# A change to a kernel

A Trainium2 kernel in raw Bass. Each change is traced through the code before it is run; then its result is given, and at the end why.

## The inputs

From the reference program:

~~~python
D_MODEL = 1024
BATCH = 1
SEQ = 256
DEPTH = 1
HEAD_DIM = 64
N_HEADS = D_MODEL // HEAD_DIM
N_HEADS_MOBA = N_HEADS // 2
N_HEADS_DIL = N_HEADS - N_HEADS_MOBA
MOBA_BLOCK = 256
MOBA_TOPK = 3
Q_BLOCK = 128
DILATED_BRANCHES = ((128, 1), (512, 4), (2048, 16))
D_FF = ((8 * D_MODEL // 3 + 255) // 256) * 256
ROPE_THETA = 10000.0
RMS_EPS = 1e-6
NEG_INF = -1e30
ATTN_SCALE = 1.0 / math.sqrt(HEAD_DIM)
kernel_name = "hybrid_moba_dilated_parallel_heads"
_drawn_inputs = setup_inputs
def setup_inputs(seed: int = 0) -> dict:
    key = jax.random.key(seed)
    ks = jax.random.split(key, 12)
    f32 = jnp.float32
    x = jax.random.normal(ks[0], (BATCH, SEQ, D_MODEL), f32)
    attn_norm = 1.0 + 0.02 * jax.random.normal(ks[1], (D_MODEL,), f32)
    w_in = jax.random.normal(ks[2], (D_MODEL, 3 * D_MODEL), f32) * D_MODEL ** -0.5
    moba_out_norm = 1.0 + 0.02 * jax.random.normal(ks[3], (N_HEADS_MOBA * HEAD_DIM,), f32)
    dil_out_norm = 1.0 + 0.02 * jax.random.normal(ks[4], (N_HEADS_DIL * HEAD_DIM,), f32)
    w_out = jax.random.normal(ks[5], (D_MODEL, D_MODEL), f32) * D_MODEL ** -0.5
    ffn_norm = 1.0 + 0.02 * jax.random.normal(ks[6], (D_MODEL,), f32)
    w_gate = jax.random.normal(ks[7], (D_MODEL, D_FF), f32) * D_MODEL ** -0.5
    w_up = jax.random.normal(ks[8], (D_MODEL, D_FF), f32) * D_MODEL ** -0.5
    w_down = jax.random.normal(ks[9], (D_FF, D_MODEL), f32) * D_FF ** -0.5
    final_norm = 1.0 + 0.02 * jax.random.normal(ks[10], (D_MODEL,), f32)
    return {"x": x, "attn_norm": attn_norm, "w_in": w_in,
            "moba_out_norm": moba_out_norm, "dil_out_norm": dil_out_norm,
            "w_out": w_out, "ffn_norm": ffn_norm, "w_gate": w_gate,
            "w_up": w_up, "w_down": w_down, "final_norm": final_norm}
def setup_inputs(seed=0):
    import zlib
    import numpy as np
    out = dict(_drawn_inputs(seed))
    spreads = {}
    factors = {'moba_out_norm': 5.565, 'dil_out_norm': 5.325, 'ffn_norm': 4.907, 'final_norm': 2.935}
    for name, (base, spread) in spreads.items():
        noise = np.random.default_rng([zlib.crc32(name.encode()), seed]).standard_normal(out[name].shape)
        drawn = base * np.exp(spread * noise) if base else spread * noise
        out[name] = __import__('jax').numpy.asarray(drawn.astype(out[name].dtype))
    for name, factor in factors.items():
        out[name] = (out[name] * factor).astype(out[name].dtype)
    return out
~~~

## The kernel

This version passes the check below. Parts that the changes do not touch are left out, as marked.

~~~python
import concourse.bass as bass
from concourse import mybir
from contextlib import ExitStack
SEQ, D_MODEL, HEAD_DIM, D_FF = 256, 1024, 64, 2816
EPS = 1e-6
MEAN_SCALE = D_MODEL ** -0.5
P = 128
SH = SEQ // P
KT = D_MODEL // P
NB = 512
GW = D_MODEL // 2
GH = GW // HEAD_DIM
HPAIRS = GH // 2
WARM = 8
SINGLES = KT
RING = 12
QUAD = 4
NQ = RING // QUAD
FC = 256
NCH = D_FF // FC
FT = FC // P
QKV_BLOCKS = 6 * KT
# ... lines 23 to 29 left out
OUT_BLOCKS = KT * D_MODEL // NB
GU_BLOCKS = KT
DOWN_BLOCKS = FT * D_MODEL // NB
STEP_BLOCKS = GU_BLOCKS + DOWN_BLOCKS
FFN0 = QKV_BLOCKS + OUT_BLOCKS
STEP1 = FFN0 + GU_BLOCKS
LAG_HI, LAG_LO = 2, 4
BLOCKS = FFN0 + NCH * STEP_BLOCKS
PAIRS = BLOCKS // 2
G_PAIRS = GU_BLOCKS // 2
STEP1_PAIR = STEP1 // 2
HR = STEP1 // RING
EARLY_HI = (RING + QUAD) // 2
TURN_BANK = (4, 5), (4, 6)
VALUE_BANK = 7, 6
SCORE_BANKS = (4, 5), (4, 5), (6, 7)
NH = NB // 2
SC_TILES = 6
RAW_B12, RAW_B11, RAW_B21, RAW_B22, RAW_P, RAW_Q, RAW_R, RAW_S = range(8)
# ... lines 49 to 58 stand in the diff
GU_BANK = 4
GU_FIRST = (4, 5), (6, 7)
COLUMNS = (0, 0), (0, 1), (1, 0), (1, 1), (0, 2), (1, 2)
QKV_AT = {gw: n for n, gw in enumerate(COLUMNS)}
SQUARES, LANDINGS = 3, 6
ROOM = (LANDINGS + SQUARES) * NB + 2 * D_MODEL
DRAW = ROOM - 8 * NB
SQ = 32
JS = P // SQ
# ... lines 68 to 168 left out
def build(nc, x, first, weights, final_norm, table, out):
# ... lines 170 to 172 left out
    with ctx:
        def sb(name, shape, dt=f32):
            return ctx.enter_context(nc.sbuf_tensor(name, shape, dt))
        def sem(name):
            return ctx.enter_context(nc.semaphore(name))
        front = sb("front", [P, FRONT_W])
        raw = sb("raw", [P, RING, NB])
        w_hi = sb("w_hi", [P, RING, NB], f32r)
        w_lo = sb("w_lo", [P, RING, NB], f32r)
# ... lines 182 to 185 left out
        h_hi = sb("h_hi", [P, 2, 8, P], f32r)
        h_lo = sb("h_lo", [P, 2, 8, P], f32r)
        xs = sb("xs", [P, SH, D_MODEL])
# ... lines 189 to 210 left out
        ssq = sb("ssq", [P, 10])
        ssq2 = sb("ssq2", [P, 10])
# ... lines 213 to 219 left out
        turned_sums = nc.dram_tensor("turned_sums", (2 * SH, SQ, P), f32, kind="Internal")
# ... lines 221 to 225 left out
        h_sums = room[:, 2 * NB:3 * NB].rearrange("p (x i b) -> p x i b", x=4, b=SQ)
        up = room[:, 3 * NB:4 * NB].rearrange("p (s f) -> p s f", s=SH)
        part_p1, part_u, part_w, part_v = probs[:, 1, :], probs[:, 2, :], probs[:, 3, :], room[:, 4 * NB:5 * NB]
        down_raw = room[:, DRAW:ROOM].rearrange("p (b n) -> p b n", n=NB)
        down_hi = o_hi[:].rearrange("p a s -> p (a s)").rearrange("p (b n) -> p b n", n=NB)
# ... lines 231 to 248 stand in the diff
            if c % 2 == 0:
                return tuple(w[:, QUAD + k:QUAD + k + n, :] for w in (w_hi, w_lo))
            if k < QUAD:
                return tuple(w[:, k:k + n, :] for w in (w_hi, w_lo))
            return tuple(w[:, k - QUAD:k - QUAD + n, :] for w in (more_hi, more_lo))
# ... lines 254 to 268 left out
        bank = [ctx.enter_context(nc.psum_tensor(f"bank{i}", [P, NB], f32)) for i in range(8)]
        placed = h_turned.rearrange("p i (x b) -> p x i b", b=SQ)
# ... lines 271 to 273 left out
        raw_full = [sem(f"raw_full{i}") for i in range(RING // 2)]
# ... lines 275 to 284 left out
        hi_ready = sem("hi_ready")
        lo_ready = sem("lo_ready")
# ... lines 287 to 322 left out
        res_done = sem("res_done")
        gu_done = sem("gu_done")
# ... lines 325 to 329 left out
        ht_hi = sem("ht_hi")
        ht_lo = sem("ht_lo")
# ... lines 332 to 334 left out
        in_down = sem("in_down")
        w_sum = sem("w_sum")
        down_hi_ready = sem("down_hi_ready")
        down_lo_ready = sem("down_lo_ready")
        down_done = sem("down_done")
        part_done = sem("part_done")
        p1_copied = sem("p1_copied")
        combined = sem("combined")
        combined_pool = sem("combined_pool")
        end_done = sem("end_done")
        ms_end = sem("ms_end")
        gained = sem("gained")
        fin_ready = sem("fin_ready")
        fin_dve = sem("fin_dve")
        out_sent = sem("out_sent")
        RSTD_ORDER = ["attn", "o0", "o1", "ffn", "final"]
        rstd_count = {n: i + 1 for i, n in enumerate(RSTD_ORDER)}
        block = ctx.enter_context(nc.Block())
        def place(T, i):
            return landed[:, T % LANDINGS, i, :], p_squares[i * SQ:(i + 1) * SQ, T % SQUARES, :, :]
        @block.sync
        def _(sp):
            def pair(q, pos, h):
                first = 2 * h
                sp.dma_start(raw[:, pos * QUAD + first:pos * QUAD + first + 2, :].rearrange("p b n -> p (b n)"),
                             weights[bass.ds(q - FIRST_QUADS, 1), :, first * NB:(first + 2) * NB]
                             .rearrange("q p n -> (q p) n")).then_inc(raw_full[2 * pos + h], 16)
            word = 0
            for i, to in enumerate(first_dst):
                words = P * to.shape[1]
                sp.dma_start(to, first[word:word + words].rearrange("(p n) -> p n", p=P)).then_inc(in_first[i], 16)
# ... lines 366 to 369 left out
            for h in range(2):
                sp.wait_ge(lo_ready, h + 1)
                pair(NQ, 0, h)
            for s in range(SH):
                sp.dma_start(xs[:, s, :], x[0, s * P:(s + 1) * P, :]).then_inc(in_x[s], 16)
            for pos in range(1, NQ):
                for h in range(2):
                    sp.wait_ge(lo_ready, 2 * pos + h + 1)
# ... lines 378 to 464 left out
        def _(pe):
            def three_pass(dst, a_hi, a_lo, slot, first, last):
                return three_products(dst, a_hi, a_lo, w_hi[:, slot, :], w_lo[:, slot, :], first, last)
            def three_products(dst, a_hi, a_lo, w1, w2, first, last):
                pe.matmul(dst, a_hi, w1, start=first, stop=False)
                pe.matmul(dst, a_hi, w2, start=False, stop=False)
                return pe.matmul(dst, a_lo, w1, start=False, stop=last)
            def x_turn(j):
                dst = bank[4 + j]
# ... lines 474 to 479 left out
            def item(it):
# ... lines 481 to 495 left out
                elif kind == "score":
# ... lines 497 to 500 left out
                    done = (g * 3 + u) * 2
# ... lines 502 to 506 left out
                    for i in range(NB // keys):
                        for r in range(2):
                            head = attention_tile(2 * u + r)[1][i]
                            rows = slice(64 * r, 64 * r + 64)
                            dst = bank[SCORE_BANKS[u][r]][:, i * keys:(i + 1) * keys]
# ... lines 512 to 521 left out
                elif kind == "values":
# ... lines 523 to 534 left out
                    for i in range(NB // keys):
                        for b in range(kb):
                            for r in range(2):
                                T, head = g * SC_TILES + 2 * u + r, attention_tile(2 * u + r)[1][i]
                                x = i * kb + b
                                dst = bank[VALUE_BANK[half]][64 * r:64 * r + 64, head // 2 * P:(head // 2 + 1) * P]
# ... lines 541 to 572 left out
            def qkv_block(i):
# ... lines 574 to 585 left out
                for s in range(SH):
                    cols = slice(s * P, (s + 1) * P)
# ... lines 588 to 590 left out
            def out_block(i, s):
# ... lines 592 to 602 left out
                k, cols = g * 4 + kk, slice(s * P, (s + 1) * P)
# ... lines 604 to 619 left out
            def gate_up(c, k, s):
                cols = slice(s * P, (s + 1) * P)
                w1, w2 = gate_up_at(c, k, 1)
                dst = gate_up_bank(c, s)
                ins = three_products(dst[:], x_hi[:, k, cols], x_lo[:, k, cols], w1[:, 0, :], w2[:, 0, :],
                                     k == 0, k == KT - 1)
                if k == KT - 1:
                    ins.then_inc(gu_done, 1)
            def gate_up_half(c, s, h):
                for k in range(QUAD * h, QUAD * h + QUAD):
                    if s == 0 and k % 2 == 0:
                        pe.wait_ge(lo_ready, STEP1_PAIR + (c - 1) * G_PAIRS + k // 2 + 1)
                    gate_up(c, k, s)
# ... lines 633 to 639 stand in the diff
                    pe.wait_ge(down_lo_ready, parts_made(c, part))
# ... lines 641 to 646 stand in the diff
                if c == 0:
                    pe.wait_ge(evacuated, 4)
                hi, lo = second_forms_at(c)
# ... lines 650 to 655 stand in the diff
                pe.wait_ge(evacuated, 2 * NCH)
                for t in range(FT):
                    for s in range(SH):
                        ins = pe.transpose(bank[GU_BANK][:, (t * SH + s) * P:(t * SH + s + 1) * P],
# ... lines 660 to 700 stand in the diff
                        pe.wait_ge(lo_ready, FFN0 // 2 + k // 2 + 1)
                    pe.wait_ge(xt_lo, KT + k + 1)
                if k == 0 and s == 1:
# ... lines 704 to 706 left out
            for k in range(QUAD):
# ... lines 708 to 712 left out
            for s in range(SH):
                for k in range(QUAD, KT):
# ... lines 715 to 718 left out
            pe.wait_ge(res_done, 8)
            def step(c):
                pe.wait_ge(evacuated, 2 * c if c > 2 else 1)
# ... lines 722 to 731 stand in the diff
        @block.scalar
        def _(act):
            act.wait_ge(warm_ready, 1)
            act.activation(warm_out[:, 0:1], warm[:, 0:1], ACT.Exp)
            def ring_loads(p):
                return 16 * (p // (RING // 2) + (0 if p % (RING // 2) < SINGLES // 2 else 1))
            def split_hi(slot, pos, loads, done):
                act.wait_ge(raw_full[pos], loads)
                if done is not None:
                    act.wait_ge(blk_done, done)
                act.activation(w_hi[:, slot:slot + 2, :], raw[:, slot:slot + 2, :], ACT.Copy).then_inc(hi_ready, 1)
            def split_single(b):
                act.wait_ge(in_first[w_load[b]], 16)
                act.activation(w_hi[:, b, :], first_w[b], ACT.Copy).then_inc(hi_ready if b % 2 else hi_single, 1)
            def split_pair(p):
                split_hi(2 * p % RING, p % (RING // 2), ring_loads(p), 2 * p - 10 if p >= RING // 2 else None)
# ... lines 748 to 754 left out
            def sum_squares(src, width, dst, scale=1.0):
# ... lines 756 to 758 left out
                act.activation(junk[:, 0:width], src, ACT.Square, scale=scale,
                               accum_out=dst).then_inc(sq_done, 1)
# ... lines 761 to 783 left out
            def item(it):
# ... lines 785 to 798 left out
                elif kind == "turn":
# ... lines 800 to 803 left out
                    src = bank[TURN_BANK[qk_i][s]][:].rearrange("p (h s) -> p h s", h=HPAIRS)
                    scale = 1.0 if qk_i else HEAD_DIM ** -0.5
                    if s == 0:
                        act.activation(qkT_first[:, qk_i, :, :], src, ACT.Copy, scale=scale).then_inc(qk_first, 1)
                        act.wait_ge(qk_first, 2 * g + qk_i + 1)
                        src, scale = qkT_first[:, qk_i, :, :], 1.0
# ... lines 810 to 850 left out
            def gate_up_hi(c, j):
                p = STEP1_PAIR + (c - 1) * G_PAIRS + j
                act.wait_ge(raw_full[j], ring_loads(STEP1_PAIR + j) + 16 * (c - 1))
                if c == 1:
                    act.wait_ge(blk_done, FFN0)
                else:
                    act.wait_ge(gu_done, 2 * c - 2)
                act.activation(gate_up_at(c, 2 * j, 2)[0], raw[:, 2 * j:2 * j + 2, :], ACT.Copy).then_inc(hi_ready, 1)
            def evacuate(c, s):
                if c == 0 and s == 0:
                    act.wait_ge(rstd_ready, rstd_count["ffn"])
                    act.wait_ge(valued, SC_TILES)
                act.wait_ge(gu_done, 2 * c + s + 1)
                if c:
                    act.wait_ge(hid_ready, SH * (c - 1) + s + 1)
                src = gate_up_bank(c, s)
                act.activation(silu[:, s, :], src[:, 0:FC], ACT.Silu, scale=rstd[:, 6 + s:7 + s])
                act.activation(up[:, s, :], src[:, FC:2 * FC], ACT.Copy,
                               scale=rstd[:, 6 + s:7 + s]).then_inc(evacuated, 1)
            def hidden_hi(c):
# ... lines 871 to 878 stand in the diff
                               h_sums, ACT.Copy).then_inc(ht_hi, 1)
            def down_first_hi(c, part):
                if part:
                    act.wait_ge(w_sum, 3 * c + 1)
                else:
                    act.wait_ge(in_down, 16 * c + 16)
# ... lines 885 to 910 stand in the diff
                               ACT.Copy).then_inc(last_hi, 1)
            gate_up_hi(1, 1)
            item(("ffnturn", 2))
            item(("ffnturn", 3))
            gate_up_hi(1, 2)
            residual_squares(1)
            act.activation(warm_out[:, 1:2], warm[:, 0:1], ACT.Silu)
            gate_up_hi(1, 3)
            evacuate(0, 0)
            evacuate(0, 1)
            act.dma_start(gain_out, final_norm.partition_broadcast(P)).then_inc(in_gout, 16)
            gate_up_hi(2, 0)
            gate_up_hi(2, 1)
            down_first_hi(0, 0)
            gate_up_hi(2, 2)
            hidden_hi(0)
            gate_up_hi(2, 3)
            down_first_hi(0, 1)
            evacuate(1, 0)
            hidden_sums_hi(0)
            evacuate(1, 1)
            gate_up_hi(3, 0)
            gate_up_hi(3, 1)
            gate_up_hi(3, 2)
            evacuate(2, 0)
            hidden_hi(1)
            hidden_sums_hi(1)
            down_second_hi(0)
            gate_up_hi(3, 3)
            evacuate(2, 1)
            def step(c):
# ... lines 942 to 979 stand in the diff
                sum_squares(xs[:, s, cols], cols.stop - cols.start, dst[:, 8 + s:9 + s], MEAN_SCALE)
            def finish(n):
                act.wait_ge(rstd_ready, rstd_count["final"])
                act.wait_ge(gained, n + 1)
                act.activation(normed[:, 0, n, :], normed[:, 0, n, :], ACT.Copy,
# ... lines 985 to 995 stand in the diff
            act.dma_start(out[0, P:2 * P, 0:NB], normed[:, 1, 0, :]).then_inc(out_sent, 16)
        @block.vector
        def _(dve):
            dve.memset(warm[:], 0.0).then_inc(warm_ready, 1)
            dve.memset(rsums[:], 1.0).then_inc(inverted, 1)
            def split_lo(slot, ready):
                dve.wait_ge(hi_ready, ready)
                dve.tensor_tensor(w_lo[:, slot:slot + 2, :], raw[:, slot:slot + 2, :],
                                  w_hi[:, slot:slot + 2, :].bitcast(f32), ALU.subtract).then_inc(lo_ready, 1)
            def split_pair(p):
                split_lo(2 * p % RING, p + 1)
            def ffn_turn(n):
                dve.wait_ge(xt_hi, KT - 1 + 2 * n + 2)
                for a in range(2):
                    k = 2 * n + a
                    dve.scalar_tensor_tensor(x_lo[:, k, :], bank[4 + n][:, a * SEQ:(a + 1) * SEQ],
                                             gain[:, G_FFN + k:G_FFN + k + 1], x_hi[:, k, :].bitcast(f32),
                                             ALU.mult, ALU.subtract).then_inc(xt_lo, 1)
            def first_lo(k):
# ... lines 1015 to 1017 left out
                dve.scalar_tensor_tensor(x_lo[:, k, :], first_x[k], gain[:, G_ATTN + k:G_ATTN + k + 1],
                                         x_hi[:, k, :].bitcast(f32), ALU.mult, ALU.subtract).then_inc(xt_lo, 1)
            dve.wait_ge(in_first[0], 16)
            dve.tensor_scalar(x_hi[:, 0, :], first_x[0], first_gain[:, G_ATTN:G_ATTN + 1], None, ALU.mult).then_inc(x0_hi, 1)
            for b in range(SINGLES):
                if QKV_ORDER[b][0] == 0:
                    first_lo(QKV_ORDER[b][1])
                dve.wait_ge(*((hi_ready, b // 2 + 1) if b % 2 else (hi_single, b // 2 + 1)))
# ... lines 1026 to 1029 left out
            def rotate(g, w, s):
                n = g * 4 + w * 2 + s
                j = QKV_AT[g, w]
                src = bank[2 * (j % 2) + s][:].rearrange("p (h d) -> p h d", h=GH)
# ... lines 1034 to 1053 left out
            def item(it):
# ... lines 1055 to 1063 left out
                elif kind == "turn":
                    _, g, qk_i, s = it
                    at = (slice(None), qk_i, slice(None), slice(s * P, (s + 1) * P))
# ... lines 1067 to 1119 left out
                elif kind == "olo":
                    _, g, s = it
                    dve.wait_ge(ot_hi, g * 2 + s + 1)
                    for k in range(KT // 2):
                        col = G_MIX + 4 * g + k
                        at = (slice(None), g * 4 + k, slice(s * P, (s + 1) * P))
# ... lines 1126 to 1128 left out
                elif kind == "residual":
                    g, n = it[1] // 2, it[1] % 2
                    dve.wait_ge(blk_done, QKV_BLOCKS + 8 * g + 4 * n + 4)
                    for s in range(SH):
# ... lines 1133 to 1135 left out
                        cols = xs[:, s, n * NB:(n + 1) * NB]
# ... lines 1137 to 1145 left out
            def gate_up_lo(c, j):
                dve.wait_ge(hi_ready, STEP1_PAIR + (c - 1) * G_PAIRS + j + 1)
                hi, lo = gate_up_at(c, 2 * j, 2)
                dve.tensor_tensor(lo, raw[:, 2 * j:2 * j + 2, :], hi.bitcast(f32), ALU.subtract).then_inc(lo_ready, 1)
            def multiply(c, s):
                dve.wait_ge(evacuated, 2 * c + s + 1)
                dve.tensor_tensor(hid[:, s, :], up[:, s, :], silu[:, s, :], ALU.mult).then_inc(hid_ready, 1)
            def turn_squares(c, s):
# ... lines 1154 to 1158 left out
                dve.transpose(turned_out[:, s, :, :],
                              hid[:, s, :].rearrange("p (x a) -> p x a", a=SQ)).then_inc(hid_turned, 1)
            def hidden_sums(c):
                dve.wait_ge(in_h, (c + 1) * 16 * JS)
                dve.tensor_tensor(h_sums[:, 0:2, :, :], placed[:, X_A21, :, :].unsqueeze(1).to_broadcast([P, 2, JS, SQ]),
                                  placed[:, X_A11:X_A22 + 1, :, :], ALU.subtract).then_inc(h_sum, 1)
                dve.wait_ge(h_sum, 3 * c + 1)
                dve.tensor_tensor(h_sums[:, H_F - H_G, :, :], placed[:, X_A11, :, :], h_sums[:, H_E - H_G, :, :],
                                  ALU.subtract).then_inc(h_sum, 1)
                dve.wait_ge(h_sum, 3 * c + 2)
                dve.tensor_tensor(h_sums[:, H_H - H_G, :, :], placed[:, X_A12, :, :], h_sums[:, H_F - H_G, :, :],
# ... lines 1170 to 1175 stand in the diff
                    hi, lo = (h[:, c % 2, x:x + n, :].rearrange("p x (i b) -> p x i b", b=SQ) for h in (h_hi, h_lo))
                    dve.tensor_tensor(lo, src, hi.bitcast(f32), ALU.subtract).then_inc(ht_lo, 1)
            def down_sums(c):
                dve.wait_ge(in_down, 16 * c + 16)
                if c:
                    dve.wait_ge(down_lo_ready, parts_made(c - 1, 2))
                dve.tensor_tensor(down_raw[:, RAW_P:RAW_Q + 1, :], down_raw[:, RAW_B11:RAW_B22 + 1:2, :],
                                  down_raw[:, RAW_B12, :].unsqueeze(1).to_broadcast([P, 2, NB]), ALU.add).then_inc(w_sum, 1)
                dve.wait_ge(w_sum, 3 * c + 1)
                dve.tensor_tensor(down_raw[:, RAW_R, :], down_raw[:, RAW_P, :], down_raw[:, RAW_B22, :],
                                  ALU.add).then_inc(w_sum, 1)
                dve.wait_ge(w_sum, 3 * c + 2)
                dve.tensor_tensor(down_raw[:, RAW_S, :], down_raw[:, RAW_R, :], down_raw[:, RAW_B21, :],
                                  ALU.add).then_inc(w_sum, 1)
            def down_first_lo(c, part):
                dve.wait_ge(down_hi_ready, parts_made(c, part))
                at, to = FORMS_A[2 * part], slice(2 * part, 2 * part + 2)
                dve.tensor_tensor(down_lo[:, to, :], down_raw[:, at:at + 2, :], down_hi[:, to, :].bitcast(f32),
                                  ALU.subtract).then_inc(down_lo_ready, 1)
            def down_second_lo(c):
                dve.wait_ge(down_hi_ready, parts_made(c, 2))
# ... lines 1197 to 1211 stand in the diff
                dve.tensor_tensor(lo, bank[GU_BANK][:], hi.bitcast(f32), ALU.subtract).then_inc(last_lo, 1)
            gate_up_lo(1, 0)
            item(("ffnturn", 2))
            item(("ffnturn", 3))
# ... lines 1216 to 1218 left out
            for s in range(SH):
                multiply(0, s)
# ... lines 1221 to 1223 left out
            down_sums(0)
            gate_up_lo(2, 2)
            down_first_lo(0, 0)
# ... lines 1227 to 1246 left out
            def step(c):
                if c == 3:
                    down_first_lo(1, 0)
                    down_first_lo(1, 1)
                gate_up_lo(c + 1, 0)
                if c > 3:
                    down_first_lo(c - 2, 0)
                    down_first_lo(c - 2, 1)
                gate_up_lo(c + 1, 1)
                hidden_sums(c - 1)
                gate_up_lo(c + 1, 2)
                multiply(c, 0)
                turn_squares(c, 0)
                hidden_lo(c - 1)
                gate_up_lo(c + 1, 3)
                down_second_lo(c - 2)
# ... lines 1263 to 1304 stand in the diff
                dve.wait_ge(res_done, done)
# ... lines 1306 to 1336 stand in the diff
        def _(pool):
            pool.memset(ones[:], 1.0).then_inc(consts_ready, 1)
            pool.memset(neg_half[:], -0.5).then_inc(consts_ready, 1)
            pool.wait_ge(consts_ready, 2)
# ... lines 1341 to 1347 left out
            def inverse_rms(cols, width, squares):
                pool.wait_ge(sq_done, squares)
                c = slice(*cols)
                link(pool.tensor_scalar(msq[:, c], ssq[:, c], 1.0 / width, EPS, ALU.mult, ALU.add))
                pool.tensor_tensor(rstd[:, c], msq[:, c], neg_half[:, c], ALU.pow).then_inc(rstd_ready, 1)
            def inverse_rms_of_parts(cols, first, second):
                c = slice(*cols)
                pool.wait_ge(sq_done, first)
# ... lines 1356 to 1360 left out
            def add_squares(n):
# ... lines 1362 to 1364 left out
                link(pool.tensor_tensor(o_halves, o_squares[:, 0:SEQ], o_squares[:, SEQ:GW], ALU.add))
                pool.tensor_tensor(o_sums[:, n % 2, :], o_halves[:, 0:P], o_halves[:, P:SEQ],
                                   ALU.add).then_inc(o_added, 1)
            def inverse_rms_of_o(g):
                c = slice(2 + 2 * g, 4 + 2 * g)
                pool.wait_ge(o_msq, g + 1)
                pool.tensor_tensor(rstd[:, c], msq[:, c], neg_half[:, c], ALU.pow).then_inc(rstd_ready, 1)
            for g in range(2):
                add_squares(2 * g)
                add_squares(2 * g + 1)
# ... lines 1375 to 1383 stand in the diff
            pool.tensor_tensor(rstd[:, 9:10], ms[:, 1:2], neg_half[:, 9:10], ALU.pow).then_inc(rstd_ready, 1)
def kernel(**inputs):
    import numpy as np
    import concourse.bacc as bacc
# ... lines 1388 to 1390 left out
    table[:, C_KEYS:C_KEYS + P] = np.eye(P).reshape(P, SQ, JS).transpose(0, 2, 1).reshape(P, P)
# ... lines 1392 to 1425 left out
    def gate_up(c):
        cols = np.arange(c * FC, (c + 1) * FC)
        if c < NCH - 1:
            cols = cols.reshape(FT, SQ, JS).transpose(2, 0, 1).reshape(-1)
# ... lines 1430 to 1441 left out
    first = np.concatenate([np.concatenate([x_turned[k] for k in row_blocks] + [qkv[b] for b in blocks]
# ... lines 1443 to 1453 left out
~~~

## The check

Each version is built for the chip and then run in the instruction-level simulator with its race detector on. The run must end, and the outputs must be finite and agree with the reference within bounds. A version can fail by a data race, a semaphore race, a deadlock, NaN or inf, wrong values, a read of memory that it has not written, or a refusal by the build. The simulator fills memory that was never written with NaN and refuses most reads of bytes that still belong to an earlier tile.

## Change 1, to the kernel above

~~~diff
--- before.py
+++ after.py
@@ -49,10 +49,11 @@
 H_A11, H_A22, H_A12, H_G, H_E, H_F, H_H = range(7)
 X_A21, X_A11, X_A22, X_A12 = range(4)
 FORMS_A, FORMS_B = range(RAW_B11, RAW_P + 1), range(RAW_Q, RAW_S + 1)
-LAST_FORMED = NCH - 2
+LAST_FORMED = NCH - 3
+UNITS_AT = {(0, 0): X_A21, (0, 1): X_A22, (1, 0): X_A11, (1, 1): X_A12}
+BLOCK_AT = {(0, 0): RAW_B11, (0, 1): RAW_B12, (1, 0): RAW_B21, (1, 1): RAW_B22}
 def parts_made(c, part):
-    order = (0, 1, 2) if c < LAST_FORMED else (0, 2, 1)
-    return 3 * c + order.index(part) + 1
+    return 3 * c + part + 1
 PRODUCTS = {1: (H_A11, RAW_B11), 2: (H_A12, RAW_B21), 3: (H_H, RAW_B22), 4: (H_A22, RAW_S),
             5: (H_E, RAW_P), 6: (H_F, RAW_R), 7: (H_G, RAW_Q)}
 PRODUCT_BANK = {1: 0, 2: 1, 5: 2, 3: 3, 7: 6, 6: 7, 4: 5}
@@ -231,18 +232,8 @@
         down_lo = o_lo[:].rearrange("p a s -> p (a s)").rearrange("p (b n) -> p b n", n=NB)
         more_hi = qkT_hi[:].rearrange("p a h s -> p (a h s)").rearrange("p (b n) -> p b n", n=NB)
         more_lo = qkT_lo[:].rearrange("p a h s -> p (a h s)").rearrange("p (b n) -> p b n", n=NB)
-        def last_parts(j):
-            if j == 0:
-                return w_hi[:, 3, :], w_lo[:, 3, :]
-            if j == 1:
-                return more_hi[:, 3, :], more_lo[:, 3, :]
-            return w_hi[:, j + 2, :], w_lo[:, j + 2, :]
         def second_forms_at(c):
-            if c < LAST_FORMED - 1:
-                return down_hi, down_lo
-            if c < LAST_FORMED:
-                return w_hi[:, 0:QUAD, :], w_lo[:, 0:QUAD, :]
-            return more_hi, more_lo
+            return (down_hi, down_lo) if c < LAST_FORMED else (w_hi[:, 0:QUAD, :], w_lo[:, 0:QUAD, :])
         def gate_up_bank(c, s):
             return bank[GU_FIRST[c][s] if c < 2 else GU_BANK]
         def gate_up_at(c, k, n):
@@ -633,7 +624,7 @@
             def product(c, n, w1, w2):
                 h, _ = PRODUCTS[n]
                 return three_products(bank[PRODUCT_BANK[n]][:], h_hi[:, c % 2, h, :], h_lo[:, c % 2, h, :], w1, w2,
-                                      c == 0, c == NCH - 2 and n not in (2, 3, 4))
+                                      c == 0, c == LAST_FORMED and n not in (2, 4))
             def down_first(c):
                 pe.wait_ge(ht_lo, 2 * c + 2)
                 for part, order in enumerate(((1, 2), (5, 3))):
@@ -641,6 +632,8 @@
                     for n in order:
                         at = PRODUCTS[n][1] - FORMS_A[0]
                         ins = product(c, n, down_hi[:, at, :], down_lo[:, at, :])
+                        if c == LAST_FORMED and n in (1, 5):
+                            ins.then_inc(part_done, 1)
                 ins.then_inc(down_done, 1)
             def down_second(c):
                 pe.wait_ge(down_lo_ready, parts_made(c, 2))
@@ -650,6 +643,8 @@
                 for n in (7, 6, 4):
                     at = PRODUCTS[n][1] - FORMS_B[0]
                     ins = product(c, n, hi[:, at, :], lo[:, at, :])
+                    if c == LAST_FORMED and n in (7, 6):
+                        ins.then_inc(part_done, 1)
                 ins.then_inc(down_done, 1)
             def turn_last_hidden():
                 pe.wait_ge(hid_ready, SH * NCH)
@@ -660,41 +655,33 @@
                                            hid[:, s, t * P:(t + 1) * P], ident)
                 ins.then_inc(ht_pe, 1)
             def last_downs():
-                c = LAST_FORMED
-                pe.wait_ge(down_lo_ready, parts_made(c, 2))
-                pe.wait_ge(ht_lo, 2 * c + 2)
-                for n in (6, 7):
-                    at = PRODUCTS[n][1] - FORMS_B[0]
-                    product(c, n, more_hi[:, at, :], more_lo[:, at, :]).then_inc(part_done, 1)
-                pe.wait_ge(down_lo_ready, parts_made(c, 1))
-                for n in (1, 5):
-                    at = PRODUCTS[n][1] - FORMS_A[0]
-                    product(c, n, down_hi[:, at, :], down_lo[:, at, :]).then_inc(part_done, 1)
+                def plain(dst, h, x, hi, lo, j, cols, first, last):
+                    return three_products(dst[:, cols], h_hi[:, h, x, :], h_lo[:, h, x, :], hi[:, j, cols], lo[:, j, cols],
+                                          first, last)
+                whole, left, right = slice(0, NB), slice(0, NH), slice(NH, NB)
+                def ninth(dst, s, n, cols, first=True):
+                    for t in range(FT):
+                        plain(dst, 1, UNITS_AT[s, t], more_hi, more_lo, BLOCK_AT[t, n], cols, first and t == 0, False)
+                def tenth(dst, s, n, cols):
+                    for t in range(FT):
+                        ins = plain(dst, 0, t * SH + s, down_hi, down_lo, 2 * t + n, cols, False, t == FT - 1)
+                    ins.then_inc(end_done, 1)
+                pe.wait_ge(lo_ready, STEP1_PAIR + (NCH - 1) * G_PAIRS + 2)
+                pe.wait_ge(ht_lo, 2 * LAST_FORMED + 3)
+                ninth(bank[PRODUCT_BANK[4]], 0, 0, whole, False)
+                pe.wait_ge(combined, 3)
+                ninth(bank[PRODUCT_BANK[6]], 0, 1, whole)
                 turn_last_hidden()
-                for n in (2, 3):
-                    at = PRODUCTS[n][1] - FORMS_A[0]
-                    product(c, n, down_hi[:, at, :], down_lo[:, at, :])
-                at = PRODUCTS[4][1] - FORMS_B[0]
-                product(c, 4, more_hi[:, at, :], more_lo[:, at, :])
-                pe.wait_ge(lo_ready, STEP1_PAIR + (NCH - 1) * G_PAIRS + 3)
+                ninth(bank[PRODUCT_BANK[2]], 1, 0, whole, False)
+                ninth(bank[PRODUCT_BANK[3]], 1, 1, left)
+                ninth(bank[PRODUCT_BANK[1]], 1, 1, right)
+                pe.wait_ge(lo_ready, STEP1_PAIR + (NCH - 1) * G_PAIRS + 4)
                 pe.wait_ge(last_lo, 1)
-                def plain(dst, t, s, n, cols, first, last):
-                    x = t * SH + s
-                    return three_products(dst[:, cols], h_hi[:, 0, x, :], h_lo[:, 0, x, :],
-                                          *(part[:, cols] for part in last_parts(2 * t + n)), first, last)
-                whole = slice(0, NB)
-                for s, n, to in ((0, 0, PRODUCT_BANK[4]), (0, 1, GU_BANK), (1, 0, PRODUCT_BANK[2])):
-                    for t in range(FT):
-                        ins = plain(bank[to], t, s, n, whole, to == GU_BANK and t == 0, t == FT - 1)
-                    ins.then_inc(end_done, 1)
-                for t in range(FT):
-                    ins = plain(bank[PRODUCT_BANK[3]], t, 1, 1, slice(0, NH), False, t == FT - 1)
-                ins.then_inc(end_done, 1)
-                pe.wait_ge(p1_copied, 1)
-                pe.wait_ge(combined, 5)
-                for t in range(FT):
-                    ins = plain(bank[PRODUCT_BANK[1]], t, 1, 1, slice(NH, NB), t == 0, t == FT - 1)
-                ins.then_inc(end_done, 1)
+                tenth(bank[PRODUCT_BANK[4]], 0, 0, whole)
+                tenth(bank[PRODUCT_BANK[6]], 0, 1, whole)
+                tenth(bank[PRODUCT_BANK[2]], 1, 0, whole)
+                tenth(bank[PRODUCT_BANK[3]], 1, 1, left)
+                tenth(bank[PRODUCT_BANK[1]], 1, 1, right)
             def first_chunk(k, s):
                 if s == 0:
                     if k % 2 == 0:
@@ -722,10 +709,13 @@
                 for h in range(2):
                     gate_up_half(c, 0, h)
                 down_first(c - 2)
+                if c == NCH - 1:
+                    down_second(c - 2)
                 pe.wait_ge(evacuated, 2 * c + 1)
                 for h in range(2):
                     gate_up_half(c, 1, h)
-                down_second(c - 2)
+                if c < NCH - 1:
+                    down_second(c - 2)
             for c in range(2, NCH):
                 step(c)
             last_downs()
@@ -871,8 +861,9 @@
                 act.wait_ge(in_h, (c + 1) * 16 * JS)
                 if c >= 2:
                     act.wait_ge(down_done, 2 * c - 2)
-                act.activation(h_hi[:, c % 2, H_A11:H_A12 + 1, :].rearrange("p x (i b) -> p x i b", b=SQ),
-                               placed[:, X_A11:X_A12 + 1, :, :], ACT.Copy).then_inc(ht_hi, 1)
+                to, src = ((h_hi[:, c % 2, H_A11:H_A12 + 1, :], placed[:, X_A11:X_A12 + 1, :, :]) if c <= LAST_FORMED else
+                           (h_hi[:, c % 2, X_A21:X_A12 + 1, :], placed))
+                act.activation(to.rearrange("p x (i b) -> p x i b", b=SQ), src, ACT.Copy).then_inc(ht_hi, 1)
             def hidden_sums_hi(c):
                 act.wait_ge(h_sum, 3 * c + 3)
                 act.activation(h_hi[:, c % 2, H_G:H_H + 1, :].rearrange("p x (i b) -> p x i b", b=SQ),
@@ -885,26 +876,28 @@
                 if c == 0:
                     act.wait_ge(blk_done, FFN0)
                 else:
-                    act.wait_ge(down_done, 2 * c if c < LAST_FORMED else 2 * c - 1)
+                    act.wait_ge(down_done, 2 * c)
                 at = FORMS_A[2 * part]
                 act.activation(down_hi[:, 2 * part:2 * part + 2, :], down_raw[:, at:at + 2, :],
                                ACT.Copy).then_inc(down_hi_ready, 1)
             def down_second_hi(c):
                 act.wait_ge(w_sum, 3 * c + 3)
-                if c < LAST_FORMED - 1:
+                if c < LAST_FORMED:
                     act.wait_ge(down_done, 2 * c + 1)
                 else:
                     act.wait_ge(gu_done, 2 * NCH - 2)
                 act.activation(second_forms_at(c)[0][:, 0:len(FORMS_B), :], down_raw[:, FORMS_B[0]:FORMS_B[-1] + 1, :],
                                ACT.Copy).then_inc(down_hi_ready, 1)
+            def ninth_down_hi(j):
+                act.wait_ge(in_down, 16 * (NCH - 1))
+                act.wait_ge(gu_done, 2 * NCH - 2)
+                at = slice(2 * j, 2 * j + 2)
+                act.activation(more_hi[:, at, :], down_raw[:, at, :], ACT.Copy).then_inc(hi_ready, 1)
             def last_down_hi(j):
-                act.wait_ge(raw_full[G_PAIRS + j // 2], ring_loads(FFN0 // 2 + 2 + j // 2) + 16)
-                if j < 2:
-                    act.wait_ge(gu_done, 2 * NCH - 2)
-                    act.activation(last_parts(j)[0], raw[:, 8 + j, :], ACT.Copy).then_inc(hi_ready, 1)
-                else:
-                    act.wait_ge(gu_done, 2 * NCH)
-                    act.activation(w_hi[:, QUAD:QUAD + 2, :], raw[:, 10:12, :], ACT.Copy).then_inc(hi_ready, 1)
+                act.wait_ge(raw_full[G_PAIRS + j], ring_loads(FFN0 // 2 + 2 + j) + 16)
+                act.wait_ge(down_done, 2 * LAST_FORMED + 1)
+                act.activation(down_hi[:, 2 * j:2 * j + 2, :], raw[:, 8 + 2 * j:10 + 2 * j, :],
+                               ACT.Copy).then_inc(hi_ready, 1)
             def last_hidden_hi():
                 act.wait_ge(ht_pe, 1)
                 act.activation(h_hi[:, 0, 0:FT * SH, :].rearrange("p x b -> p (x b)"), bank[GU_BANK][:],
@@ -942,38 +935,34 @@
                 if c == 3:
                     down_first_hi(1, 0)
                     down_first_hi(1, 1)
-                if c < NCH - 1:
-                    gate_up_hi(c + 1, 0)
-                else:
-                    last_down_hi(0)
+                gate_up_hi(c + 1, 0)
                 if c > 3:
                     down_first_hi(c - 2, 0)
                     down_first_hi(c - 2, 1)
-                if c < NCH - 1:
-                    gate_up_hi(c + 1, 1)
-                else:
-                    down_second_hi(c - 2)
+                gate_up_hi(c + 1, 1)
                 hidden_hi(c - 1)
-                if c < NCH - 1:
-                    gate_up_hi(c + 1, 2)
-                else:
-                    last_down_hi(1)
+                gate_up_hi(c + 1, 2)
                 evacuate(c, 0)
                 hidden_sums_hi(c - 1)
-                if c < NCH - 1:
-                    gate_up_hi(c + 1, 3)
-                    down_second_hi(c - 2)
-                else:
-                    down_first_hi(c - 1, 0)
-                    down_second_hi(c - 1)
-                    down_first_hi(c - 1, 1)
+                gate_up_hi(c + 1, 3)
+                down_second_hi(c - 2)
                 evacuate(c, 1)
-                if c == NCH - 1:
-                    last_down_hi(2)
-            for c in range(3, NCH):
+            def last_step(c):
+                down_first_hi(c - 2, 0)
+                down_first_hi(c - 2, 1)
+                down_second_hi(c - 2)
+                hidden_hi(c - 1)
+                evacuate(c, 0)
+                act.wait_ge(part_done, 1)
+                act.activation(part_p1, bank[PRODUCT_BANK[1]][:], ACT.Copy).then_inc(p1_copied, 1)
+                ninth_down_hi(0)
+                ninth_down_hi(1)
+                last_down_hi(0)
+                last_down_hi(1)
+                evacuate(c, 1)
+            for c in range(3, NCH - 1):
                 step(c)
-            act.wait_ge(part_done, 3)
-            act.activation(part_p1, bank[PRODUCT_BANK[1]][:], ACT.Copy).then_inc(p1_copied, 1)
+            last_step(NCH - 1)
             last_hidden_hi()
             def end_squares(s, cols, dst, done):
                 act.wait_ge(res_done, done)
@@ -985,11 +974,11 @@
                                scale=rstd[:, 8:9]).then_inc(fin_ready, 1)
             end_squares(0, slice(0, NB), ssq, 9)
             end_squares(0, slice(NB, 2 * NB), ssq2, 10)
-            finish(0)
             end_squares(1, slice(0, NB), ssq, 11)
             end_squares(1, slice(NB, NB + NH), ssq2, 12)
+            finish(0)
             finish(1)
-            act.wait_ge(gained, 3)
+            act.wait_ge(gained, 4)
             act.wait_ge(rstd_ready, rstd_count["final"] + 1)
             act.activation(normed[:, 1, 0, :], normed[:, 1, 0, :], ACT.Copy, scale=rstd[:, 9:10]).then_inc(fin_ready, 1)
             act.wait_ge(fin_ready, 3)
@@ -1170,6 +1159,10 @@
                                   ALU.subtract).then_inc(h_sum, 1)
             def hidden_lo(c):
                 dve.wait_ge(ht_hi, 2 * c + 1)
+                if c > LAST_FORMED:
+                    hi, lo = (h[:, c % 2, 0:len(UNITS_AT), :].rearrange("p x (i b) -> p x i b", b=SQ) for h in (h_hi, h_lo))
+                    dve.tensor_tensor(lo, placed, hi.bitcast(f32), ALU.subtract).then_inc(ht_lo, 1)
+                    return
                 for x, n, src in ((H_A11, 3, placed[:, X_A11:X_A12 + 1, :, :]), (H_G, 4, h_sums)):
                     if x:
                         dve.wait_ge(ht_hi, 2 * c + 2)
@@ -1197,15 +1190,16 @@
                 hi, lo = second_forms_at(c)
                 dve.tensor_tensor(lo[:, 0:len(FORMS_B), :], down_raw[:, FORMS_B[0]:FORMS_B[-1] + 1, :],
                                   hi[:, 0:len(FORMS_B), :].bitcast(f32), ALU.subtract).then_inc(down_lo_ready, 1)
+            def ninth_down_lo(j):
+                dve.wait_ge(hi_ready, STEP1_PAIR + (NCH - 1) * G_PAIRS + j + 1)
+                at = slice(2 * j, 2 * j + 2)
+                dve.tensor_tensor(more_lo[:, at, :], down_raw[:, at, :], more_hi[:, at, :].bitcast(f32),
+                                  ALU.subtract).then_inc(lo_ready, 1)
             def last_down_lo(j):
-                dve.wait_ge(hi_ready, STEP1_PAIR + (NCH - 1) * G_PAIRS + j + 1)
-                if j < 2:
-                    hi, lo = last_parts(j)
-                    dve.tensor_tensor(lo, raw[:, 8 + j, :], hi.bitcast(f32), ALU.subtract).then_inc(lo_ready, 1)
-                else:
-                    to = slice(QUAD, QUAD + 2)
-                    dve.tensor_tensor(w_lo[:, to, :], raw[:, 10:12, :], w_hi[:, to, :].bitcast(f32),
-                                      ALU.subtract).then_inc(lo_ready, 1)
+                dve.wait_ge(hi_ready, STEP1_PAIR + (NCH - 1) * G_PAIRS + 2 + j + 1)
+                at = slice(2 * j, 2 * j + 2)
+                dve.tensor_tensor(down_lo[:, at, :], raw[:, 8 + 2 * j:10 + 2 * j, :], down_hi[:, at, :].bitcast(f32),
+                                  ALU.subtract).then_inc(lo_ready, 1)
             def last_hidden_lo():
                 dve.wait_ge(last_hi, 1)
                 hi, lo = (h[:, 0, 0:FT * SH, :].rearrange("p x b -> p (x b)") for h in (h_hi, h_lo))
@@ -1263,42 +1257,37 @@
                 down_sums(c - 1)
                 multiply(c, 1)
                 turn_squares(c, 1)
+            p1, p3, p5, p6, p7 = (bank[PRODUCT_BANK[n]][:] for n in (1, 3, 5, 6, 7))
+            c11, c12, c22 = xs[:, 1, 0:NB], xs[:, 1, NB:2 * NB], xs[:, 0, NB:2 * NB]
             def last_step(c):
-                last_down_lo(0)
                 down_first_lo(c - 2, 0)
                 down_first_lo(c - 2, 1)
                 down_second_lo(c - 2)
-                hidden_sums(c - 1)
+                hidden_lo(c - 1)
+                multiply(c, 0)
+                dve.wait_ge(p1_copied, 1)
+                dve.tensor_tensor(c11, p1, c11, ALU.add).then_inc(combined, 1)
+                dve.wait_ge(down_done, 2 * LAST_FORMED + 1)
+                dve.tensor_tensor(c12, p3, c12, ALU.add).then_inc(combined, 1)
+                ninth_down_lo(0)
+                dve.wait_ge(part_done, 4)
+                dve.tensor_tensor(part_u, p6, part_p1, ALU.subtract).then_inc(combined, 1)
+                dve.wait_ge(combined, 3)
+                dve.tensor_tensor(part_w, p7, part_u, ALU.add).then_inc(combined, 1)
+                dve.tensor_tensor(part_v, p5, part_u, ALU.add).then_inc(combined, 1)
+                dve.tensor_tensor(c22, p7, c22, ALU.add).then_inc(combined, 1)
+                ninth_down_lo(1)
+                dve.wait_ge(combined, 6)
+                dve.tensor_tensor(c22, c22, part_v, ALU.add).then_inc(combined, 1)
+                last_down_lo(0)
                 last_down_lo(1)
-                multiply(c, 0)
-                down_sums(c - 1)
-                hidden_lo(c - 1)
-                down_first_lo(c - 1, 0)
-                down_second_lo(c - 1)
-                down_first_lo(c - 1, 1)
                 multiply(c, 1)
             for c in range(3, NCH - 1):
                 step(c)
             last_step(NCH - 1)
-            last_down_lo(2)
-            p1, p5, p6, p7 = (bank[PRODUCT_BANK[n]][:] for n in (1, 5, 6, 7))
-            c11, c22 = xs[:, 1, 0:NB], xs[:, 0, NB:2 * NB]
-            dve.wait_ge(part_done, 2)
-            dve.tensor_tensor(c22, p7, c22, ALU.add).then_inc(combined, 1)
-            dve.wait_ge(p1_copied, 1)
-            dve.tensor_tensor(part_u, p6, part_p1, ALU.subtract).then_inc(combined, 1)
-            dve.wait_ge(combined, 2)
-            dve.tensor_tensor(part_w, p7, part_u, ALU.add).then_inc(combined, 1)
             last_hidden_lo()
-            dve.wait_ge(part_done, 4)
-            dve.tensor_tensor(part_v, p5, part_u, ALU.add).then_inc(combined, 1)
-            dve.tensor_tensor(c11, p1, c11, ALU.add).then_inc(combined, 1)
-            dve.wait_ge(combined, 4)
-            dve.tensor_tensor(c22, c22, part_v, ALU.add).then_inc(combined, 1)
-            dve.wait_ge(combined, 6)
-            def add_end(s, n, cols, done, src):
+            def add_end(s, n, cols, src):
                 at = slice(n * NB + cols.start, n * NB + cols.stop)
-                dve.wait_ge(end_done, done)
                 dve.tensor_tensor(xs[:, s, at], src[:, cols], xs[:, s, at], ALU.add).then_inc(res_done, 1)
             def with_gain(s, n, cols, done):
                 at = slice(n * NB + cols.start, n * NB + cols.stop)
@@ -1306,31 +1295,34 @@
                 dve.tensor_tensor(normed[:, s, n, cols], xs[:, s, at], gain_out[:, at], ALU.mult).then_inc(gained, 1)
             full, left, right = slice(0, NB), slice(0, NH), slice(NH, NB)
             dve.wait_ge(in_gout, 16)
-            dve.wait_ge(combined_pool, 1)
-            add_end(0, 0, full, 1, bank[PRODUCT_BANK[4]])
+            dve.wait_ge(combined_pool, 2)
+            dve.wait_ge(combined, 7)
+            dve.wait_ge(end_done, 1)
+            add_end(0, 0, full, bank[PRODUCT_BANK[4]])
             with_gain(0, 0, full, 9)
-            add_end(0, 1, full, 2, bank[GU_BANK])
+            dve.wait_ge(end_done, 2)
+            add_end(0, 1, full, bank[PRODUCT_BANK[6]])
             with_gain(0, 1, full, 10)
-            add_end(1, 0, full, 3, bank[PRODUCT_BANK[2]])
-            with_gain(1, 0, full, 11)
-            dve.wait_ge(combined_pool, 2)
-            add_end(1, 1, left, 4, bank[PRODUCT_BANK[3]])
-            add_end(1, 1, right, 4, bank[PRODUCT_BANK[3]])
+            dve.wait_ge(end_done, 3)
+            add_end(1, 0, full, bank[PRODUCT_BANK[2]])
+            dve.wait_ge(end_done, 4)
+            add_end(1, 1, left, bank[PRODUCT_BANK[3]])
             with_gain(1, 1, left, 12)
+            dve.wait_ge(end_done, 5)
+            add_end(1, 1, right, bank[PRODUCT_BANK[1]])
             dve.wait_ge(sq_done, 10)
             dve.tensor_scalar(ms[:, 0:1], ssq[:, 9:10], ssq2[:, 9:10], EPS, ALU.add, ALU.add).then_inc(ms_end, 1)
+            last = xs[:, 1, NB + NH:2 * NB]
             dve.wait_ge(res_done, 13)
-            add_end(1, 1, right, 5, bank[PRODUCT_BANK[1]])
-            last = xs[:, 1, NB + NH:2 * NB]
-            dve.wait_ge(res_done, 14)
             dve.wait_ge(ms_end, 1)
             dve.tensor_tensor_reduce(out=normed[:, 1, 1, right], in0=last, in1=last, scale=1.0 / D_MODEL,
                                      scalar=ms[:, 0:1], op0=ALU.mult, op1=ALU.add,
                                      accum_out=ms[:, 1:2]).then_inc(ms_end, 1)
+            with_gain(1, 0, full, 11)
             dve.wait_ge(rstd_ready, rstd_count["final"] + 1)
             dve.scalar_tensor_tensor(normed[:, 1, 1, right], last, rstd[:, 9:10], gain_out[:, NB + NH:2 * NB],
                                      ALU.mult, ALU.mult).then_inc(fin_dve, 1)
-            dve.wait_ge(gained, 4)
+            dve.wait_ge(gained, 3)
             dve.tensor_scalar(normed[:, 1, 1, left], normed[:, 1, 1, left], rstd[:, 9:10], None,
                               ALU.mult).then_inc(fin_dve, 1)
         @block.gpsimd
@@ -1375,9 +1367,9 @@
                 inverse_rms_of_o(g)
             inverse_rms_of_parts((6, 8), 4, 6)
             c21, c12 = xs[:, 0, 0:NB], xs[:, 1, NB:2 * NB]
-            pool.wait_ge(combined, 3)
+            pool.wait_ge(combined, 4)
             pool.tensor_tensor(c21, c21, part_w, ALU.subtract).then_inc(combined_pool, 1)
-            pool.wait_ge(combined, 4)
+            pool.wait_ge(combined, 5)
             pool.tensor_tensor(c12, c12, part_v, ALU.add).then_inc(combined_pool, 1)
             inverse_rms_of_parts((8, 9), 7, 8)
             pool.wait_ge(ms_end, 2)
~~~

### Trace

1. Hunks in order, with NCH = 11, FT = 2, G_PAIRS = 4, STEP1_PAIR = 30.
- `LAST_FORMED` goes from 9 to 8. `UNITS_AT` and `BLOCK_AT` are new, and `parts_made` = 3c+part+1.
- `last_parts` is removed. `second_forms_at(8)` gives `w_hi/w_lo[:, 0:4]`.
- `product`: stop at c = 8, except products 2 and 4.
- `down_first` and `down_second`: `part_done` counts products 1, 5, 7, 6 of c = 8.
- `last_downs`: chunks 9 and 10 become plain matmuls into banks 5, 7, 1, 3 (left), 0 (right).
- PE `step(10)`: `down_second(8)` moves before `gate_up_half(10, 1, h)`.
- ACT `hidden_hi(9)` copies all of `placed`. New are `ninth_down_hi`, `last_down_hi` into `down_hi`, and `last_step`. `finish(0)` moves later, and the wait becomes `gained` 4.
- DVE: `hidden_lo(9)`, `ninth_down_lo`, `last_down_lo`, seven `combined` increments inside `last_step`, and a reordered ending.
- Pool: the `combined` waits become 4 and 5.

2. Banks: P1→0, P2→1, P3→3, P4→5, P5→2, P6→7, P7→6, GU_BANK = 4. On PE, `part_done` counts 1 = P1, 2 = P5, 3 = P7, 4 = P6. `down_done` reaches 17 on P3 of `down_first(8)` and 18 on P4. The Trainium skill, "TensorE: Matmul & The Clock Gate", states that matmuls start and end in program order.

3. `combined` on DVE counts 1 = c11+p1, 2 = c12+p3, 3 = `part_u`, 4 = `part_w`, 5 = `part_v`, 6 = c22+p7, 7 = c22+`part_v`. Pool's 4 covers `part_w`, and its 5 covers `part_v` and the DVE write of c12. The DVE read-after-write pairs carry `combined` 3 and 6. Bank 0 is read by ACT and then by DVE behind `p1_copied` 1, so two engines never share it. p3 waits on `down_done` 17. p6, p7 and p5 follow `part_done` 4.

4. Does PE overwrite a bank that DVE still reads? `pe.wait_ge(combined, 3)` precedes `ninth` with start into bank 7, and count 3 is the p6 read. It also covers counts 1 and 2, the reads of banks 0 and 3, which `ninth(..., right)` and `ninth(..., left)` write later. Banks 2 and 6, read at counts 4 to 6, are not written again. ACT's read of bank 0 lies behind count 1 through `p1_copied`.

5. Accumulation. Banks 5 and 1 keep P4 and P2 open with `first=False`. Banks 7, 3 and 0 start afresh at t = 0, which clears the bits of the bank, and `tenth` adds on the same columns. Each bank holds one group at a time. `turn_last_hidden` touches only bank 4, behind `evacuated` 22.

6. Algebra. From `down_sums`, P = b11+b12, Q = b22+b12, R = P+b22, S = R+b21. From `hidden_sums`, G = A21−A11, E = A21−A22, F = A11−E, H = A12−F. Then c11 = P1+P2 = A11·b11+A12·b21, so token half 1 uses A11 for t = 0 and A12 for t = 1, as in `UNITS_AT`. c12 = P3+P5+P6−P1 = A11·b12+A12·b22. c22 = P7+P5+P6−P1 = A21·b12+A22·b22. c21 = P4−P7−P6+P1 = A21·b11+A22·b21. These match `BLOCK_AT[t, n]` and `UNITS_AT[0, t]`. All of P3 now enters through `combined` 2, which replaces the old `add_end` on the right half of bank 3. `hidden_hi(9)` places `placed` at indices 0..3 in X order, in slot 9 % 2 = 1, which is what `ninth` reads.

7. Counts of `hi_ready` and `lo_ready`. The gate/up pairs end at 30+40 = 70. ACT gives ninth 71 and 72, last 73 and 74. DVE waits for 71, 72, 73, 74. PE waits for `lo_ready` 72 before `ninth` and 74 before `tenth`. `ht_hi` is 18 after c = 8 and 19 from `hidden_hi(9)`; `ht_lo` reaches 19 = 2·8+3.

8. Reused buffers.
- `more_hi[:, 0:4]` is read by PE for odd chunks, the last being 9, and `gu_done` 20 closes it.
- `w_hi[:, 0:4]` for `down_second_hi(8)` has the same wait. Chunk 10 is even and reads slots 4..11.
- `down_hi` in `down_first_hi(8)` waits `down_done` 16, since `down_second(7)` reads `down_hi`. `down_second_hi(7)` waits 15.
- `last_down_hi` waits 17, which is past PE's last read of `down_hi` and `down_lo`. DVE's `down_first_lo(8)` fed that matmul.
- `h_hi` slot 1 in `hidden_hi(9)` waits `down_done` 16. `h_lo` follows through `ht_hi` 19.
- `last_hidden_hi` writes slot 0 behind `ht_pe`, after `down_second(8)` on PE.
- `part_p1` is written earlier than before. It aliases `probs`, which the attention phase finished with before `valued` in `evacuate(0, 0)`.

9. Does the load of `down_raw` for chunk 9 still come? The sync lines that issue it are left out. The old code made `down_lo_ready` 27 with part 2 of chunk 8, and the new order gives 27 at the same instruction, with `in_down` 160 then read by `ninth_down_hi`. `w_sum` ends at 27 and `h_sum` at 27. `down_raw` slots 0..3 hold b12, b11, b21, b22 and keep those indices in `more_hi`. The `raw_full` waits for j = 0, 1 equal the old ones for j//2 = 0, 1.

10. Cycles in step 10. PE runs half (10,0), then `down_first(8)` (needs 25, 26) and `down_second(8)` (27). ACT makes the hi parts of those first, needing from PE only `down_done` 16 and `gu_done` 20 from step 9. `evacuate(10, 0)` needs `gu_done` 21 and `hid_ready` 19. `hidden_hi(9)` needs `in_h` from `turn_squares(9, ·)`. `last_down_hi` needs `down_done` 17, which PE gives without ACT's later work. `evacuate(10, 1)` needs `gu_done` 22, which PE gives after `evacuated` 21, and `hid_ready` 20. `multiply(10, 1)` gives `hid_ready` 22 after `last_down_lo(1)`, none of which needs `last_downs`. PE's `combined` 3 and `lo_ready` 72 come earlier in DVE order. The wait graph has no loop here.

11. Ending. `res_done` counts 9 (0,0), 10 (0,1), 11 (1,0), 12 left, 13 right, and `last` waits for 13. `gained` counts 1, 2, 3 = (1,1,left), 4 = (1,0). ACT's 4 guards `normed[:, 1, 0]` and DVE's 3 guards the left half. `sq_done` reaches 7, 8, 9, 10 from the four `end_squares`; DVE waits for 10 only after giving 12. `finish(0)` needs Pool's 7 and 8. `combined_pool` 2 and `combined` 7 precede every `add_end` on xs. c11 was written at count 1, under that wait. Each `add_end` waits for its `end_done` 1..5, and PE then writes other banks: 5, 7, 1, 3, 0 are all distinct. Each DVE instruction takes one PSUM input, and Pool reads SBUF only.

12. Weighing. No fault follows from the printed lines: counts, banks and algebra agree. The riskiest new access is PE restarting banks 7, 3 and 0 while DVE combines the products, closed by `pe.wait_ge(combined, 3)`. Next comes `last_down_hi` overwriting `down_hi`, closed by `down_done` 17. The remaining doubt lies in the unprinted sync waits for the last loads. The version should pass.

Verdict before the run: it passes the check (chance of passing: 85 in 100).

### Result

The version passed the check. It also gave the right result on a Trainium2 chip.

## Why change 1 passed

A near version failed with a data race:

~~~text
PsumBankConflict: PSUM bank conflict (core 0): DVE READ(bank0) and the earlier Activation READ(bank0) both use PSUM bank 0, partitions 0-31, and nothing orders them: the earlier instruction is Activation instruction #275 and engine DVE is only synchronized with Activation instructions through #274.
Prior Instruction I-2575 : ACT Activation wait:S[part_done]>=1 out=[dt.float32@probs_set+512:[[2048, 128], [1, 512]]] in=[dt.float32@bank0_set:[[512, 128], [1, 512]], 0, 1, 0] func=ActivationFunctionType.Copy  update:S[p1_copied]++1
[cut]
~~~

From that version to this one (the hunks that bear on the fault; 8 others are left out):

~~~diff
--- before.py
+++ after.py
@@ -1268,15 +1266,17 @@
                 hidden_lo(c - 1)
                 multiply(c, 0)
-                dve.wait_ge(part_done, 1)
+                dve.wait_ge(p1_copied, 1)
                 dve.tensor_tensor(c11, p1, c11, ALU.add).then_inc(combined, 1)
+                dve.wait_ge(down_done, 2 * LAST_FORMED + 1)
+                dve.tensor_tensor(c12, p3, c12, ALU.add).then_inc(combined, 1)
                 ninth_down_lo(0)
                 dve.wait_ge(part_done, 4)
-                dve.wait_ge(p1_copied, 1)
                 dve.tensor_tensor(part_u, p6, part_p1, ALU.subtract).then_inc(combined, 1)
-                dve.wait_ge(combined, 2)
+                dve.wait_ge(combined, 3)
                 dve.tensor_tensor(part_w, p7, part_u, ALU.add).then_inc(combined, 1)
                 dve.tensor_tensor(part_v, p5, part_u, ALU.add).then_inc(combined, 1)
+                dve.tensor_tensor(c22, p7, c22, ALU.add).then_inc(combined, 1)
                 ninth_down_lo(1)
-                dve.wait_ge(combined, 4)
+                dve.wait_ge(combined, 6)
                 dve.tensor_tensor(c22, c22, part_v, ALU.add).then_inc(combined, 1)
                 last_down_lo(0)
~~~

The easiest place to break was PSUM bank 0, which holds product 1 and has two readers. ACT copies it into `part_p1` behind `act.wait_ge(part_done, 1)`, and DVE adds it with `dve.tensor_tensor(c11, p1, c11, ALU.add)`. The line that keeps them apart is `dve.wait_ge(p1_copied, 1)` before that add: the count rises only when the ACT copy completes.

The near version had `dve.wait_ge(part_done, 1)` there and waited for `p1_copied` only later, before `part_u`. Both engines were released by the same PE increment. The message names the ACT side (I-2575, wait on `part_done`, reading bank0, updating `p1_copied`); the DVE read is the `c11` add, the only DVE read of bank 0 in `last_step` that stood before the `p1_copied` wait. The kernel before the change was protected because `dve.wait_ge(p1_copied, 1)` stood earlier on DVE than its `c11` add.

The rule comes from the message and from the Trainium skill, "PSUM — Partial Sum Buffer": two engines on one bank and quadrant at once collide, reads against reads included, raising a hardware error and returning wrong data.

The next risk is PE restarting banks 7, 3 and 0. `pe.wait_ge(combined, 3)` follows the DVE reads of `p1`, `p3` and `p6` (counts 1, 2, 3), and through `p1_copied` the ACT read. A version without that wait was not run.

The trace in hindsight. Step 3 decided it: bank 0 is read by ACT, then by DVE "behind `p1_copied` 1"; step 4 closed the restarts of banks 7, 3 and 0. Step 1 is false in one number: the printed constants give `FFN0` = 48 + 16 = 64, `STEP1` = 72 and `STEP1_PAIR` = 36, not 30. The `hi_ready` and `lo_ready` counts of steps 7 and 10 are therefore 6 too low: the gate/up pairs end at 76, the ninth and last parts give 77 to 80, and PE waits for `lo_ready` 78 and 80. The pairing of counts and waits holds, since the waits on DVE and PE use the same constant.

Steps 8 and 9 rested in part on left-out lines: step 8 took the end of the attention phase's use of `probs` from `valued`, and step 9 inferred the chunk 9 load and the `raw_full` counts from the old waits. The run ended with right values, which settles the doubt about the sync waits. Step 12 named `combined` 3 as the riskiest guard; the near version failed at the `p1_copied` wait instead.

To carry over. When a change moves a VectorE read of a PSUM bank that ScalarE also reads, check that one read waits on the other's completion count. A shared wait on the matmul's semaphore releases both at once, and two reads of one bank and quadrant collide.
